# A change to a kernel

A Trainium2 kernel in raw Bass. Each change is traced through the code before it is run; then its result is given, and at the end why.

## The inputs

From the reference program:

~~~python
D_MODEL = 1024
BATCH = 1
SEQ = 512
DEPTH = 2
CHUNK = 64
HEAD_DIM = 64
N_HEADS = (D_MODEL // 2) // HEAD_DIM
N_KV_HEADS = N_HEADS // 4
Q_PER_KV = N_HEADS // N_KV_HEADS
ATTN_WIDTH = N_HEADS * HEAD_DIM
KV_WIDTH = N_KV_HEADS * HEAD_DIM
WINDOW = 128
WINDOW_CHUNKS = WINDOW // CHUNK
POOL_WINDOWS = (2, 4, 8, 16)
POOL_GROUPS = len(POOL_WINDOWS)
POOL_WIDTH = D_MODEL // 2
POOL_GROUP_DIM = POOL_WIDTH // POOL_GROUPS
D_FF = ((8 * D_MODEL // 3 + 255) // 256) * 256
IN_WIDTH = ATTN_WIDTH + 2 * KV_WIDTH + POOL_WIDTH + 2 * D_MODEL
ROPE_THETA = 10000.0
EPS = 1e-6
N_ADA = 9
kernel_name = "hybrid_swa_sink_pool_macaron_adaln"
_drawn_inputs = setup_inputs
def setup_inputs(seed: int = 0) -> dict:
    key = jax.random.key(seed)
    ks = jax.random.split(key, 20)
    f32 = jnp.float32
    def nrm(k, shape, scale):
        return jax.random.normal(k, shape, f32) * scale
    x = nrm(ks[0], (BATCH, SEQ, D_MODEL), 1.0)
    c = nrm(ks[1], (BATCH, D_MODEL), 1.0)
    start = jax.random.randint(ks[2], (BATCH, 1), 0, 64, dtype=jnp.int32) * CHUNK
    positions = start + jnp.arange(SEQ, dtype=jnp.int32)[None, :]
    return {
        "x": x,
        "c": c,
        "positions": positions,
        "w_ada": nrm(ks[3], (DEPTH, D_MODEL, N_ADA * D_MODEL), 0.5 * D_MODEL ** -0.5),
        "b_ada": nrm(ks[4], (DEPTH, N_ADA * D_MODEL), 0.02),
        "norm_g": 1.0 + nrm(ks[5], (DEPTH, 3, D_MODEL), 0.05),
        "w_ff1_up": nrm(ks[6], (DEPTH, D_MODEL, 2 * D_FF), D_MODEL ** -0.5),
        "w_ff1_down": nrm(ks[7], (DEPTH, D_FF, D_MODEL), D_FF ** -0.5),
        "w_in": nrm(ks[8], (DEPTH, D_MODEL, IN_WIDTH), D_MODEL ** -0.5),
        "q_norm_g": 1.0 + nrm(ks[9], (DEPTH, HEAD_DIM), 0.05),
        "k_norm_g": 1.0 + nrm(ks[10], (DEPTH, HEAD_DIM), 0.05),
        "sinks": nrm(ks[11], (DEPTH, N_HEADS), 0.5),
        "w_pool_grp": nrm(ks[12], (DEPTH, POOL_GROUPS, POOL_GROUP_DIM, POOL_GROUP_DIM), POOL_GROUP_DIM ** -0.5),
        "pool_scale": 1.0 + nrm(ks[13], (DEPTH, POOL_WIDTH), 0.1),
        "w_attn_o": nrm(ks[14], (DEPTH, ATTN_WIDTH, D_MODEL), ATTN_WIDTH ** -0.5),
        "w_pool_o": nrm(ks[15], (DEPTH, POOL_WIDTH, D_MODEL), POOL_WIDTH ** -0.5),
        "w_out": nrm(ks[16], (DEPTH, D_MODEL, D_MODEL), D_MODEL ** -0.5),
        "w_ff2_up": nrm(ks[17], (DEPTH, D_MODEL, 2 * D_FF), D_MODEL ** -0.5),
        "w_ff2_down": nrm(ks[18], (DEPTH, D_FF, D_MODEL), D_FF ** -0.5),
    }
def setup_inputs(seed=0):
    import zlib
    import numpy as np
    out = dict(_drawn_inputs(seed))
    spreads = {}
    factors = {'norm_g': 2.914, 'q_norm_g': 8.0, 'k_norm_g': 8.0, 'sinks': 8.0}
    for name, (base, spread) in spreads.items():
        noise = np.random.default_rng([zlib.crc32(name.encode()), seed]).standard_normal(out[name].shape)
        drawn = base * np.exp(spread * noise) if base else spread * noise
        out[name] = __import__('jax').numpy.asarray(drawn.astype(out[name].dtype))
    for name, factor in factors.items():
        out[name] = (out[name] * factor).astype(out[name].dtype)
    return out
~~~

## The kernel

This version passes the check below. Parts that the changes do not touch are left out, as marked.

~~~python
from contextlib import ExitStack
import numpy as np
import concourse.bass as bass
from concourse import mybir
F32 = mybir.dt.float32
F32R = mybir.dt.float32r
I32 = mybir.dt.int32
ALU = mybir.AluOpType
ACT = mybir.ActivationFunctionType
AX_X = mybir.AxisListType.X
P = 128
D = 1024
S = 512
DEPTH = 2
CHUNK = 64
# ... lines 16 to 19 left out
QPK = N_HEADS // N_KV
# ... lines 21 to 35 left out
STAGE_SLOTS, BANKS = 3, 5
STAGE_W = HALF_FT * 2 * P
HI_W = HALF_FT * P
AHEAD = 3
BLOCKS = 4
BLOCK_W = D // BLOCKS
START_TILES = 4
UNITS = 5
PLAIN = 4
FIRST_ORDER = (0, 2, 1, 3)
FF_TILES = 2 * HALF_FT + KT
# ... lines 47 to 52 left out
MIX_TILES = T_OUT + KT
# ... lines 54 to 56 left out
assert all(a + k == b for (a, k), (b, _) in zip(MIX_LOADS, MIX_LOADS[1:]))
TILES = 4 * FF_TILES + MIX_TILES
# ... lines 59 to 81 left out
FIRST = AHEAD
# ... lines 83 to 112 left out
def trunk(nc, x, c, positions, w_ada, b_ada, norm_g, w_ff1_up, w_ff1_down, w_in, q_norm_g, k_norm_g,
          sinks, w_pool_grp, pool_scale, w_attn_o, w_pool_o, w_out, w_ff2_up, w_ff2_down, consts, out):
    ctx = ExitStack()
    with ctx:
# ... lines 117 to 182 left out
        ones = at("ones", [P, 1], F32, region(32))
        rows = at("rows", [P, DEPTH, P], F32, r_g)
        c_rows = at("c_rows", [KT, P], F32, r_g + DEPTH * P * 4)
# ... lines 186 to 189 left out
        bias_t = at("bias_t", [P, START_TILES], F32, region(START_TILES * 4))
        x_ss = at("x_ss", [P, JT], F32, region(32))
        vec = at("vec", [P, DEPTH, N_ROWS], F32, region(DEPTH * N_ROWS * 4))
        lay = at("lay", [P, N_ROWS], F32, region(N_ROWS * 4))
        sink_all = at("sink_all", [P, DEPTH, 4], F32, region(DEPTH * 16))
# ... lines 195 to 219 left out
        bank = [ctx.enter_context(nc.psum_tensor(f"bank{i}", [P, S], F32)) for i in range(BANKS)]
        ps5, ps6, ps7 = [ctx.enter_context(nc.psum_tensor(f"ps{i}", [P, S], F32)) for i in (5, 6, 7)]
        def out_bank(t):
            return (ps5, ps6, ps7, bank[2], bank[0], bank[1])[t % OUT_BANKS]
# ... lines 224 to 227 left out
        def sem(name):
            return ctx.enter_context(nc.semaphore(name))
# ... lines 230 to 236 left out
        plain_used = sem("plain_used")
        bias_kept = sem("bias_kept")
        bias_summed = sem("bias_summed")
# ... lines 240 to 279 left out
        pads_zeroed = sem("pads_zeroed")
# ... lines 281 to 295 left out
        turned = sem("turned")
# ... lines 297 to 299 left out
        x_kept = sem("x_kept")
        x_kept_act = sem("x_kept_act")
# ... lines 302 to 312 left out
        def tiles_before(l, i, half=0):
            return l * TILES + (0, 2 * FF_TILES, 2 * FF_TILES + MIX_TILES)[i] + half * FF_TILES
# ... lines 315 to 325 left out
        def turn_sets(l, i, half):
            if half:
                return [range(FF_GROUPS)] if i == 0 else []
            return [range(1), range(1, FF_GROUPS)] if i == 0 or l < DEPTH - 1 else [range(1)]
        def turns_before(l, i, half=0):
            return 5 * l + (0, 3, 3)[i] + 2 * half
        def ff_pieces(l, i, half):
            if i == 0:
                return FF_ADA
            return (FF_ADA if l < DEPTH - 1 else KT) * (1 - half)
# ... lines 336 to 346 left out
        def depth(kind, n):
            if kind == "ff":
                return KT if n < 2 * HALF_FT or n >= FF_TILES else HALF_FT
            return QPK if T_Y <= n < T_OUT else KT
        def slot_of(kind, n):
            if kind == "first":
                return n % 2, 1, n // 2
            if kind == "ff" or n >= MIX_TILES:
# ... lines 355 to 362 left out
        def stage_tile(t, kind, n):
            s, _, j = slot_of(kind, n)
# ... lines 365 to 378 left out
        N_LATE = 16 * (2 * DEPTH + 1)
        block = ctx.enter_context(nc.Block())
        @block.sync
        def _(sp):
            def ff_half(l, i, half, up, down):
# ... lines 384 to 386 left out
                for n in range(FF_LOADS):
                    s = n % STAGE_SLOTS
                    dst = stage[s][:, :].rearrange("p (k c) -> p k c", c=2 * P)
                    early = l + i + half == 0 and n < STAGE_SLOTS
                    if not early:
                        last = 2 * n - 5 + (l + i + half == 0 and n == STAGE_SLOTS)
                        sp.wait_ge(tile_done, tiles_before(l, i, half) + last + DONE)
                        if l + i + half == 0 and n == STAGE_SLOTS:
                            sp.wait_ge(bias_summed, 1)
# ... lines 396 to 399 left out
                    else:
                        m = 2 * (n - HALF_FT)
                        sp.dma_start(dst[:, :, :], down_v[l, :, half * HALF_FT:(half + 1) * HALF_FT, m * P:(m + 2) * P]
# ... lines 403 to 409 left out
            def up_load(up_v, l, half, n):
                s = n % STAGE_SLOTS
                dst = stage[s][:, :].rearrange("p (k c) -> p k c", c=2 * P)
                at = (half * HALF_FT + n) * P
                for j in range(2):
                    sp.dma_start(dst[:, 0:KT, j * P:(j + 1) * P], up_v[l, :, :, at + j * D_FF:at + P + j * D_FF]
                                 ).then_inc(loaded[s], LOADED // 2)
            def unit_load(u):
                src = w_ada.rearrange("l (k p) n -> l p k n", p=P)
                for i, (v, b) in enumerate(unit_blocks(u)):
                    sp.dma_start(ada_block[unit_at(u) + i][:, :, :],
                                 src[0, :, :, v * D + b * BLOCK_W:v * D + (b + 1) * BLOCK_W]).then_inc(unit_in[u], 16)
            def first_load(j):
                up_v = w_ff1_up.rearrange("l (k p) n -> l p k n", p=P)
                dst = stage[j][:, 0:KT * 2 * P].rearrange("p (k c) -> p k c", c=2 * P)
                sp.dma_start(dst[:, :, :], up_v[0, :, :, j * D_FF:j * D_FF + 2 * P]).then_inc(loaded[j], LOADED)
            def ada_piece(l, i, half, a):
                g, k = divmod(a, KT)
                src = w_ada.rearrange("l (k p) n -> l k p n", p=P)
# ... lines 429 to 434 left out
                sp.dma_start(ada_stage[a % ADA_SLOTS][:, :], src[l + (i > 0 and g > 0), k, :, v * D:(v + 1) * D]
                             ).then_inc(ada_in[a % ADA_SLOTS], 16)
            def mix(l):
# ... lines 438 to 441 left out
                for n, (t, k) in enumerate(MIX_LOADS):
                    s = n % STAGE_SLOTS
                    dst = stage[s][:, 0:KT * 2 * P].rearrange("p (k c) -> p k c", c=2 * P)
# ... lines 445 to 449 left out
                    if t < T_K:
                        for j in range(2):
                            for g in range(N_KV):
                                col = Q_OFF + (g * QPK + t + j) * HEAD
                                for h in range(2):
                                    at = j * P + h * HEAD + g * HALF
                                    sp.dma_start(dst[:, :, at:at + HALF], in_v[l, :, :, col + h * HALF:col + (h + 1) * HALF]
                                                 ).then_inc(loaded[s], LOADED // 8)
                    elif t == T_K:
                        for g in range(N_KV):
                            for h in range(2):
                                at, col = h * HEAD + g * HALF, K_OFF + g * HEAD + h * HALF
                                sp.dma_start(dst[:, :, at:at + HALF], in_v[l, :, :, col:col + HALF]
                                             ).then_inc(loaded[s], LOADED // 8)
                        sp.dma_start(dst[:, :, P:2 * P], in_v[l, :, :, K_OFF + KV_W:K_OFF + 2 * KV_W]
                                     ).then_inc(loaded[s], LOADED // 2)
                    elif t < T_Y:
                        col = P_OFF + (t - T_P) * P
                        sp.dma_start(dst[:, :, 0:k * P], in_v[l, :, :, col:col + k * P]).then_inc(loaded[s], LOADED)
                    elif t < T_OUT:
                        m = (t - T_Y) // 2
                        for g in range(N_KV):
                            sp.dma_start(dst[g * HEAD:(g + 1) * HEAD, 0:QPK, 0:P],
                                         ao_v[l, g, :, :, m * P:(m + 1) * P]).then_inc(loaded[s], LOADED // 4)
                        sp.dma_start(dst[:, 0:4, P:2 * P], po_v[l, :, :, m * P:(m + 1) * P]
                                     ).then_inc(loaded[s], LOADED // 2)
                    else:
                        sp.dma_start(dst[:, :, :], out_v[l, :, :, (t - T_OUT) * P:(t - T_OUT + 2) * P]
# ... lines 478 to 492 left out
            for l in range(DEPTH):
# ... lines 494 to 505 left out
        def _(pool):
# ... lines 507 to 511 left out
            def window_sums(l, g):
# ... lines 513 to 515 left out
                src = pool_in[g % 2]
                for i in range(g + 1):
# ... lines 518 to 521 left out
                    nc.gpsimd.tensor_tensor(pool_s[i % 2][:, PAD:], src[:, PAD:], src[:, PAD - step:PAD + S - step],
                                            ALU.add).then_inc(pool_step, 1)
                    src = pool_s[i % 2]
            nc.gpsimd.memset(ones[:, :], 1.0).then_inc(pads_zeroed, 1)
# ... lines 526 to 529 left out
            for i in range(DEPTH):
# ... lines 531 to 533 left out
            for row, src in ((C_QG, q_norm_g), (C_KG, k_norm_g)):
                for i in range(DEPTH):
                    twice = src[i:i + 1, :].rearrange("o (h c) -> o h c", h=2).unsqueeze(2).to_broadcast([1, 2, N_KV, HALF])
                    pool.dma_start(rows[row:row + 1, i, :].rearrange("p (h g c) -> p h g c", h=2, g=N_KV), twice
                                  ).then_inc(consts_in, 16)
            pool.wait_ge(lo_ready, START_TILES)
            for l in range(DEPTH):
                for half in range(2):
                    for n in range(0 if l or half else START_TILES - AHEAD, FF_TILES):
                        low_part("ff", tiles_before(l, 0, half), n + AHEAD)
                for n in range(MIX_TILES):
                    if n == 1:
                        pool.wait_ge(hi_ready, tiles_before(l, 1) + AHEAD + 1)
                        for t in (*pool_in, *pool_s):
                            nc.gpsimd.memset(t[:, 0:PAD], 0.0).then_inc(pads_zeroed, 1)
                        pool.wait_ge(pads_zeroed, l * 4 + 5)
                    if T_P - 1 <= n < T_P + 3:
                        window_sums(l, n - T_P + 1)
                pool.wait_ge(lo_ready, tiles_before(l, 2) + AHEAD)
                for half in range(2):
                    for n in range(FF_TILES - AHEAD * (l == DEPTH - 1 and half == 1)):
                        low_part("ff", tiles_before(l, 2, half), n + AHEAD)
        @block.scalar
        def _(act):
            def round_weights(kind, tiles, loads, n):
                s, count, _ = slot_of(kind, n)
                act.wait_ge(loaded[s], LOADED * (loads + count))
                act.wait_ge(tile_done, tiles + n - BANKS + DONE)
                nc.scalar.activation(hi_tile(n, depth(kind, n)), stage_tile(stage, kind, n), ACT.Copy
                                     ).then_inc(hi_ready, 1)
            def square(e, step):
                m, frames = ((step, slice(0, S)) if step < KT - 2
                             else (KT - 2 + (step - KT) % 2, slice(0, FH) if step < KT else slice(FH, S)))
                act.wait_ge(x_updated, x_before(*divmod(e, 3)) - HX + step + 1)
                added = {KT - 1: KT - 2, KT: KT - 3, KT + 1: KT - 1}.get(step, step - 1)
                if added > 0:
                    act.wait_ge(squares_added, (KT - 1) * (e - 1) + added)
                nc.scalar.activation((squares if m else sq_sum)[:, frames], x_t[:, m, frames], ACT.Square
                                     ).then_inc(squared, 1)
            def square_tile(e, m):
                square(e, m)
                if m == KT - 1:
                    square(e, KT)
            def round_u(l, i):
                for q in range(U_STEPS):
                    h, k = divmod(q, KT)
                    if q == 3:
                        square(event(l, i), KT + 1)
                    act.wait_ge(xs_ready, (l * 3 + i) * U_STEPS + q + 1)
                    nc.scalar.activation(u_hi[:, k, h * FH:(h + 1) * FH], xs[:, q % XS_SLOTS, :], ACT.Identity,
                                         bias=shift_b[:, i, 0, k:k + 1]).then_inc(u_hi_ready, 1)
# ... lines 585 to 593 stand in the diff
                        act.wait_ge(tile_done, tiles + n + DONE)
                        if j >= 2:
                            act.wait_ge(product_ready, products_before(l, i, half) + j - 1)
                        bias = 0.0
                        if l + i + half == 0 and n < START_TILES:
                            act.wait_ge(bias_ready, 1)
                            bias = bias_t[:, n:n + 1]
                        nc.scalar.activation(silu[:, j % 2, :], bank[n % BANKS][:, :], ACT.Silu, bias=bias
                                             ).then_inc(silu_ready, 1)
                    if l + i + half == 0 and n == 2:
                        positions_load()
                    if l + i + half == 0 and n == 15:
                        act.wait_ge(setup_step, DEPTH + 8)
                        nc.scalar.activation(sin_t[:, :], angle[:, :], ACT.Sin).then_inc(act_step, 1)
                        nc.scalar.activation(cos_t[:, :], angle[:, :], ACT.Sin, scale=0.5).then_inc(act_step, 1)
                    if n >= 2 * HALF_FT and half == 1 and event(l, i) + 1 < 3 * DEPTH:
                        square_tile(event(l, i) + 1, n - 2 * HALF_FT)
            def positions_load():
                act.wait_ge(u_lo_ready, U_STEPS)
                act.dma_start(pos_i[:, :], positions[0].partition_broadcast(P)).then_inc(late_in, 16)
                with nc.allow_non_contiguous_dma(reason="eight sinks"):
                    for i in range(DEPTH):
# ... lines 616 to 631 left out
            def mix(l):
                tiles, loads = tiles_before(l, 1), loads_before(l, 1)
                for n in range(MIX_TILES):
                    if not T_P <= n < T_Y:
                        round_weights("mix", tiles, loads, n + AHEAD)
                    if n == T_P + 1:
                        for h in range(2):
                            act.wait_ge(v_turned, l * 2 + h + 1)
                            nc.scalar.activation(v_win[:, 4 * h:4 * h + 4, :].rearrange("p c d -> p (c d)"),
                                                 (ps6, ps7)[h][:, :], ACT.Copy).then_inc(v_kept, 1)
                    if T_P <= n < T_P + 4:
                        act.wait_ge(tile_done, tiles + n + DONE)
                        if n == T_P:
                            act.wait_ge(pads_zeroed, l * 4 + 5)
                        if n >= T_P + 2:
                            act.wait_ge(pool_grouped, l * 4 + n - T_P - 1)
                        nc.scalar.activation(pool_in[n % 2][:, PAD:], bank[n % BANKS][:, :], ACT.Copy
# ... lines 649 to 654 left out
                    if n < 5:
                        act.wait_ge(tile_done, tiles + n + DONE)
                        if n >= 2:
                            act.wait_ge(qk_summed, l * 5 + n - 1)
                        nc.scalar.activation(qk_sq[n % 2][:, :], bank[n % BANKS][:, :], ACT.Square).then_inc(qk_squared, 1)
                    if T_GA <= n < T_Y:
                        g = n - T_GA
                        act.wait_ge(tile_done, tiles + n + DONE)
                        dst = gate_a[:, g, :] if g < KT else gate_p[g - KT][:, :]
                        if 3 <= g < KT:
                            act.wait_ge(k_ready, 2 * (l + 1))
                        nc.scalar.activation(dst, bank[n % BANKS][:, :], ACT.Tanh, scale=0.5
# ... lines 667 to 669 left out
                    if T_P <= n < T_Y:
                        round_weights("mix", tiles, loads, n + AHEAD)
# ... lines 672 to 675 left out
            act.wait_ge(pads_zeroed, 1)
            nc.scalar.activation(x_ss[:, 0:1], ones[:, :], ACT.Silu).then_inc(table_ready, 1)
# ... lines 678 to 688 left out
            for j in (2, 3):
                act.wait_ge(turned, 2 * j + 2)
                nc.scalar.activation(x_t[:, 4:KT, j * P:(j + 1) * P],
                                     bank[(2 * j + 1) % 4][:, :].rearrange("p (m f) -> p m f", f=P), ACT.Copy
                                     ).then_inc(x_kept_act, 1)
            def first_weights(n):
                kind = "first" if n < START_TILES else "ff"
                s, count, _ = slot_of(kind, n)
                act.wait_ge(loaded[s], LOADED * count)
                nc.scalar.activation(hi_tile(n, KT), stage_tile(stage, kind, n), ACT.Copy).then_inc(hi_ready, 1)
            def plain_u(k):
                act.wait_ge(xs_ready, 2 * k + 2)
                nc.scalar.activation(u_hi[:, k, :], x_full(k)[:, :], ACT.Copy).then_inc(plain_hi, 1)
            def first_u(k):
                act.wait_ge(xs_ready, 2 * k + 2)
                if k < PLAIN:
                    act.wait_ge(first_vec, 9)
                    act.wait_ge(plain_used, 1)
                nc.scalar.activation(u_hi[:, k, :], x_full(k)[:, :], ACT.Identity, bias=shift_b[:, 0, 0, k:k + 1]
                                     ).then_inc(u_hi_ready, 2)
            plain_u(0)
            plain_u(1)
            first_weights(0)
            first_weights(2)
            plain_u(2)
            plain_u(3)
            first_weights(1)
            first_weights(3)
            for k in range(PLAIN, KT):
                first_u(k)
# ... lines 719 to 724 stand in the diff
                for half in range(2):
                    ff_half(l, 0, half)
                round_u(l, 1)
                mix(l)
                round_u(l, 2)
                for half in range(2):
                    ff_half(l, 2, half)
            for t in range(1, 2 * JT, 2):
                h, j = divmod(t, JT)
                act.wait_ge(turned, KT + t + 1)
                nc.scalar.activation(out_rows[:, j, h * D // 2:(h + 1) * D // 2], out_bank(t)[:, :], ACT.Copy
                                     ).then_inc(turned_kept_act, 1)
        @block.vector
        def _(dve):
            def rsqrt_step(count, src, columns, over, step):
                v, y, t = nw_v[:, columns], nw_y[:, columns], nw_t[:, columns]
                if step:
                    dve.wait_ge(newton, count + step)
                if step == 0:
                    ins = nc.vector.tensor_scalar(v, src, 1.0 / over, EPS, ALU.mult, ALU.add)
# ... lines 745 to 756 left out
            def low_part(kind, base, n):
                dve.wait_ge(hi_ready, base + (FIRST_ORDER[n] if kind == "first" else n) + 1)
# ... lines 759 to 788 left out
            def normalise(l, i, last_update=None):
                base = (l * 3 + i) * U_STEPS
                def scaled(q):
# ... lines 792 to 797 left out
                    nc.vector.scalar_tensor_tensor(xs[:, q % XS_SLOTS, :], x_t[:, k, frames], scale[:, i, k:k + 1],
                                                   (ps6, ps7)[h][:, frames], ALU.mult, ALU.mult).then_inc(xs_ready, 1)
# ... lines 800 to 821 left out
            def update_x(l, i, half, m, n, tiles):
                dve.wait_ge(tile_done, tiles + n + DONE)
                update(i, m, bank[n % BANKS], slice(0, S))
                if half == (i != 1) and m >= 2 and event(l, i) + 1 < 3 * DEPTH:
# ... lines 826 to 835 left out
            def close_first(l, i):
                e, last = event(l, i) + 1, event(l, i) + 1 == 3 * DEPTH
                for j in range(2):
                    dve.wait_ge(half_done, 6 * l + 2 * i + j + 1)
                    update(i, KT - 2 + j, bank[j], slice(0, FH))
                    if not last:
                        add_squares(e, KT - 3 + j)
            def close_second(l, i, j, done):
                dve.wait_ge(tile_done, done + j)
                update(i, KT - 2 + j, bank[BANKS - 2 + j], slice(FH, S))
# ... lines 846 to 886 left out
            def ff_half(l, i, half):
                tiles = tiles_before(l, i, half)
                count = products_before(l, i, half)
                for n in range(FF_TILES):
                    if n < 2 * HALF_FT and n % 2 == 1:
                        j = n // 2
                        dve.wait_ge(silu_ready, count + j + 1)
                        dve.wait_ge(tile_done, tiles + n + DONE)
                        if j:
                            dve.wait_ge(h_lo_ready, count + j)
                        if l + i + half == 0 and n < START_TILES:
                            if j == 0:
                                dve.wait_ge(bias_ready, 1)
                            ins = nc.vector.scalar_tensor_tensor(prod[:, j % 2, :], bank[n % BANKS][:, :], bias_t[:, n:n + 1],
                                                                 silu[:, j % 2, :], ALU.add, ALU.mult)
                        else:
                            ins = nc.vector.tensor_tensor(prod[:, j % 2, :], silu[:, j % 2, :], bank[n % BANKS][:, :], ALU.mult)
# ... lines 904 to 909 left out
                    if n >= 2 * HALF_FT and (half == 0 or n < FF_TILES - 2):
                        update_x(l, i, half, n - 2 * HALF_FT, n, tiles)
# ... lines 912 to 927 left out
            def read_tile(tiles, n, dst):
                dve.wait_ge(tile_done, tiles + n + DONE)
                nc.vector.tensor_copy(dst, bank[n % BANKS][:, :]).then_inc(mix_read, 1)
            def rotate(l, t):
                count = l * 15 + 3 * t
                g = C_KG if t == T_K else C_QG
                src = bank[t % BANKS]
# ... lines 935 to 937 left out
                nc.vector.scalar_tensor_tensor(rope_a[:, :], src[:, :], lay[:, g:g + 1], cos_t[:, :], ALU.mult, ALU.mult
                                               ).then_inc(rope_step, 1)
                for h in range(2):
                    to, other = slice(h * HEAD, (h + 1) * HEAD), slice((1 - h) * HEAD, (2 - h) * HEAD)
                    ins = nc.vector.scalar_tensor_tensor(rope_b[to, :], src[other, :], lay[other, g:g + 1], sin_t[other, :],
# ... lines 943 to 951 left out
            def qk_factors(l):
# ... lines 953 to 967 left out
                for h in range(2):
                    ins = nc.vector.tensor_copy(wide[:, h, :, :, :], y_k.to_broadcast([P, JT, N_KV, HALF]))
# ... lines 970 to 990 left out
            def attend(l, a):
# ... lines 992 to 1008 left out
                if a >= 2:
# ... lines 1010 to 1012 left out
                    for g in range(N_KV):
                        r = slice(g * HEAD, (g + 1) * HEAD)
                        o = ps7[r, g * 256:(g + 1) * 256].rearrange("p (t q) -> p t q", q=CHUNK)
                        dst = h_hi[r, 0:QPK, ch * CHUNK:(ch + 1) * CHUNK]
                        nc.vector.tensor_copy(dst, o).then_inc(attn_step, 1)
                        dve.wait_ge(attn_step, count + 2 * g + 1)
                        nc.vector.tensor_tensor(h_lo[r, LO:LO + QPK, ch * CHUNK:(ch + 1) * CHUNK], o, dst, ALU.subtract
                                                ).then_inc(attn_step, 1)
                if a < N_CHUNKS:
# ... lines 1022 to 1029 left out
                    nc.vector.tensor_tensor(p, p, inv_den[:, :].unsqueeze(2).to_broadcast([P, 4, w]), ALU.mult
                                            ).then_inc(soft_step, 1)
            def merged(l, n, tiles):
                m, which = divmod(n - T_Y, 2)
                count = (l * KT + m) * 4
                dve.wait_ge(tile_done, tiles + n + DONE)
                if which == 0:
# ... lines 1037 to 1040 left out
                    nc.vector.scalar_tensor_tensor(merge[:, 0, :], gate_a[:, m, :], 1.0, bank[n % BANKS][:, :],
                                                   ALU.add, ALU.mult).then_inc(mix_read, 1)
                    return
                nc.vector.scalar_tensor_tensor(merge[:, 1, :], gate_p[m][:, :], 1.0, bank[n % BANKS][:, :],
# ... lines 1045 to 1052 left out
            def mix(l):
                tiles = tiles_before(l, 1)
                dve.wait_ge(lo_ready, tiles + AHEAD)
                for n in range(MIX_TILES):
                    if not T_V <= n < T_Y:
                        low_part("mix", tiles, n + AHEAD)
# ... lines 1059 to 1068 left out
                    if n == T_V:
                        read_tile(tiles, n, v_t[:, :])
# ... lines 1071 to 1081 left out
                    if T_Y <= n < T_OUT:
                        merged(l, n, tiles)
                    if T_OUT <= n < MIX_TILES - 2:
                        update_x(l, 1, 0, n - T_OUT, n, tiles)
                    elif n == MIX_TILES - 2:
                        close_first(l, 1)
                    if T_V <= n < T_Y:
                        low_part("mix", tiles, n + AHEAD)
            def angle_step(step):
                dve.wait_ge(setup_step, DEPTH + step)
                if step == 0:
                    dve.wait_ge(late_in, N_LATE)
                    ins = nc.vector.tensor_copy(angle[:, :], pos_i[:, :])
                elif step == 1:
                    ins = nc.vector.tensor_scalar(angle[:, :], angle[:, :], consts_s[:, K_FREQ:K_FREQ + 1], None, ALU.mult)
                elif step == 2:
                    ins = nc.vector.tensor_scalar(turns[:, :], angle[:, :], float(1.0 / (2 * np.pi)), ROUND, ALU.mult, ALU.add)
                elif step == 3:
                    ins = nc.vector.tensor_scalar(turns[:, :], turns[:, :], ROUND, None, ALU.subtract)
                elif step < 7:
                    ins = nc.vector.scalar_tensor_tensor(angle[:, :], turns[:, :], -(TWO_PI_1, TWO_PI_2, TWO_PI_3)[step - 4],
                                                         angle[:, :], ALU.mult, ALU.add)
                else:
# ... lines 1105 to 1111 stand in the diff
                at = (N_ADA - 2) * KT
                bias = lay[:, C_ADA + at:C_ADA + at + 2 * KT].rearrange("p (v k) -> p v k", k=KT)
                if u == BLOCKS:
                    summed = ps5[:, 0:P].rearrange("p (k r) -> p k r", r=SQ)[:, :, 0]
                    nc.vector.tensor_tensor(shift_b[:, 0, 0, 0:PLAIN], summed, bias[:, 0, 0:PLAIN], ALU.add).then_inc(first_vec, 1)
                    return
                k = slice(2 * u, 2 * u + 2)
                if u < 2:
                    nc.vector.tensor_tensor(shift_b[:, 0, 1, k], ps5[:, 0:2], bias[:, 1, k], ALU.add).then_inc(first_vec, 1)
                else:
                    summed = ps5[:, 0:P].rearrange("p (v k r) -> p v k r", v=2, r=SQ)[:, :, :, 0]
                    nc.vector.tensor_tensor(shift_b[:, 0, :, k], summed, bias[:, :, k], ALU.add).then_inc(first_vec, 1)
                dve.wait_ge(first_vec, 2 * u + 1)
                nc.vector.scalar_tensor_tensor(scale[:, 0, k], shift_b[:, 0, 1, k], 1.0, lay[:, C_NORM + 2 * u:C_NORM + 2 * u + 2],
                                               ALU.add, ALU.mult).then_inc(first_vec, 1)
            def unit_xs(u):
                dve.wait_ge(first_vec, 2 * u + 2)
                for k in (2 * u, 2 * u + 1):
                    if k == 0:
                        dve.wait_ge(rstd_spread, 2)
                    if k == 4:
                        dve.wait_ge(x_kept_act, 2)
# ... lines 1134 to 1138 left out
            def first_low(k):
                dve.wait_ge(u_hi_ready, 2 * ((k - PLAIN) % KT) + 2)
                nc.vector.scalar_tensor_tensor(u_lo[:, k, :], x_full(k)[:, :], shift_b[:, 0, 0, k:k + 1], u_hi[:, k, :],
                                               ALU.add, ALU.subtract).then_inc(u_lo_ready, 2)
# ... lines 1143 to 1145 left out
            for g in (0, 1, 2, 3, 4, 6):
                j, h = divmod(g, 2)
                dve.wait_ge(turned, g + 1)
                nc.vector.tensor_copy(x_t[:, 4 * h:4 * h + 4, j * P:(j + 1) * P],
                                      bank[g % 4][:, :].rearrange("p (m f) -> p m f", f=P)).then_inc(x_kept, 1)
# ... lines 1151 to 1153 left out
            for l in range(DEPTH):
                dve.wait_ge(rows_turned, l + 1)
                nc.vector.tensor_copy(vec[:, l, :], (ps6, ps7)[l][:, 0:N_ROWS]).then_inc(setup_step, 1)
            dve.wait_ge(setup_step, DEPTH)
            nc.vector.tensor_copy(lay[:, :], vec[:, 0, :]).then_inc(vec_step, 1)
            unit_vectors(0)
            unit_xs(0)
            unit_vectors(1)
            plain_low(0)
            plain_low(1)
            unit_xs(1)
            plain_low(2)
            plain_low(3)
            for n in FIRST_ORDER:
                low_part("first", 0, n)
            for u in (2, 3):
                unit_vectors(u)
                unit_xs(u)
                first_low(2 * u)
                first_low(2 * u + 1)
            unit_vectors(4)
            first_low(0)
            dve.wait_ge(bias_summed, 1)
# ... lines 1177 to 1184 stand in the diff
                                        ).then_inc(setup_step, 1)
                nc.vector.tensor_tensor(cos_t[:, :], cos_t[:, :], cos_t[:, :], ALU.mult).then_inc(setup_step, 1)
                dve.wait_ge(setup_step, DEPTH + 10)
                nc.vector.tensor_scalar(cos_t[:, :], cos_t[:, :], -2.0, 1.0, ALU.mult, ALU.add).then_inc(setup_step, 1)
            def new_layer(l):
                nc.vector.tensor_copy(lay[:, :], vec[:, l, :]).then_inc(vec_step, 1)
                vectors(l, 0)
            for l in range(DEPTH):
                for half in range(2):
                    ff_half(l, 0, half)
                vectors(l, 1)
                to_next(l, 0, tiles_before(l, 1) - 2 + DONE)
                mix(l)
                vectors(l, 2)
                to_next(l, 1, tiles_before(l, 2) - 2 + DONE)
                for half in range(2):
                    ff_half(l, 2, half)
                if l < DEPTH - 1:
                    new_layer(l + 1)
                    to_next(l, 2, tiles_before(l + 1, 0) - 2 + DONE)
            for t in range(0, 2 * JT, 2):
                h, j = divmod(t, JT)
                if h:
                    close_second(DEPTH - 1, 2, j // 2, tiles_before(DEPTH, 0) - 2 + DONE)
# ... lines 1209 to 1212 left out
        def _(pe):
            mm = nc.tensor.matmul
            def tile(kind, base, n, rhs_hi, rhs_lo, before=None, middle=None, order=None):
# ... lines 1216 to 1220 left out
                for k in order:
                    if before:
                        before(k)
                    mm(bank[n % BANKS][:, :], hi[:, k, :], rhs_hi(k), start=(k == order[0]), stop=False)
                    mm(bank[n % BANKS][:, :], hi[:, k, :], rhs_lo(k), start=False, stop=False)
                    last = mm(bank[n % BANKS][:, :], lo[:, k, :], rhs_hi(k), start=False, stop=(k == order[-1]))
# ... lines 1227 to 1231 left out
            def close_tiles(kind, l, i, rhs_hi, rhs_lo, x_count, between=None):
                n_tiles, e = (FF_TILES if kind == "ff" else MIX_TILES), event(l, i) + 1
                end = tiles_before(*divmod(e, 3))
                for p in range(4):
# ... lines 1236 to 1240 left out
                    dst = bank[n % BANKS if h else j][:, frames]
# ... lines 1242 to 1245 left out
                    for k in range(k_n):
                        mm(dst, hi[:, k, :], rhs_hi(k)[:, frames], start=(k == 0), stop=False)
                        mm(dst, hi[:, k, :], rhs_lo(k)[:, frames], start=False, stop=False)
                        last = mm(dst, lo[:, k, :], rhs_hi(k)[:, frames], start=False, stop=(k == k_n - 1))
                        if e < 3 * DEPTH and p == 2 and k == SUM_K:
                            norm_sum(e, 0)
                        if e < 3 * DEPTH and p == 3 and k == SPREAD_K:
# ... lines 1253 to 1256 left out
            def norm_sum(e, h):
                pe.wait_ge(squares_added, (KT - 1) * (e - 1) + KT - 2 + h)
                for j in (2 * h, 2 * h + 1):
                    mm(ps5[:, j:j + 1], sq_sum[:, j * P:(j + 1) * P], ones[:, :], start=(j == 2 * h), stop=False,
                       skip_group_check=True)
                pe.wait_ge(squared, HX * (e - 1) + KT + 2 * h)
                for j in (2 * h, 2 * h + 1):
                    last = mm(ps5[:, j:j + 1], squares[:, j * P:(j + 1) * P], ones[:, :], start=False, stop=True,
                              skip_group_check=True)
                last.then_inc(norm_summed, 1)
            def norm_spread(l, i, h):
                pe.wait_ge(newton, newton_before(norm_call(l, i, h) + 1))
                for j in (2 * h, 2 * h + 1):
                    last = mm((ps6, ps7)[h][:, j * P:(j + 1) * P], nw_y[:, j:j + 1].to_broadcast([P, P]), ident,
                              start=True, stop=True)
                last.then_inc(rstd_spread, 1)
            def first_tiles(l, i, kind):
# ... lines 1274 to 1277 left out
                for h in range(2):
                    frames = slice(h * FH, (h + 1) * FH)
                    for k in range(KT):
                        step = (l * 3 + i) * U_STEPS + h * KT + k + 1
                        pe.wait_ge(u_hi_ready, step)
                        for n in range(FIRST):
                            hi, lo = hi_tile(n, KT), stage_tile(w_lo, kind, n)
                            mm(bank[n][:, frames], hi[:, k, :], u_hi[:, k, frames], start=(k == 0), stop=False)
                            mm(bank[n][:, frames], lo[:, k, :], u_hi[:, k, frames], start=False, stop=False)
                        pe.wait_ge(u_lo_ready, step)
                        for n in range(FIRST):
                            last = mm(bank[n][:, frames], hi_tile(n, KT)[:, k, :], u_lo[:, k, frames], start=False,
# ... lines 1290 to 1301 left out
            def ff_half(l, i, half):
# ... lines 1303 to 1305 left out
                def one(n):
# ... lines 1307 to 1313 left out
                    if l + i + half == 0 and n == START_TILES:
                        tile("ff", base, n, *u_parts(), before=shifted, order=(4, 5, 6, 7, 0, 1, 2, 3))
                    elif n < 2 * HALF_FT:
                        tile("ff", base, n, *u_parts())
                    else:
                        tile("ff", base, n, *h_parts(),
# ... lines 1320 to 1323 left out
                for n in range(FIRST if l or i or half else START_TILES, FF_TILES - 2 * half):
# ... lines 1325 to 1327 left out
            def qk_sum(l, t):
                pe.wait_ge(qk_squared, l * 5 + t + 1)
                for j in range(JT):
                    last = mm(ps5[32 * j:32 * j + 32, 0:P], heads_of(t), qk_sq[t % 2][:, j * P:(j + 1) * P],
                              start=(t == 0), stop=(t == 4))
                last.then_inc(qk_summed, 1)
            def turn_qk(l):
                pe.wait_ge(qk_kept, l + 1)
                for c in range(2):
                    for h in range(2):
                        last = mm(ps5[h * HEAD:(h + 1) * HEAD, (1 + c) * P:(2 + c) * P], qk_rows[:, c * CHUNK:(c + 1) * CHUNK],
                                  ident, start=True, stop=True)
                last.then_inc(qk_turned, 1)
            def turn_v(l):
                pe.wait_ge(mix_read, l * READS + 1)
                for h in range(2):
                    for c in range(4 * h, 4 * h + 4):
                        first = max(c - 1, 0) * CHUNK
                        last = nc.tensor.transpose((ps6, ps7)[h][:, (c % 4) * P:(c % 4 + 1) * P],
                                                   v_t[:, first:first + P], ident)
                    last.then_inc(v_turned, 1)
            def spread_k(l):
                pe.wait_ge(k_widened, l + 1)
                pe.wait_ge(v_kept, l * 2 + 2)
                for j in range(JT):
                    last = mm(ps6[:, j * P:(j + 1) * P], rstd_b[:, j * P:(j + 1) * P], ident, start=True, stop=True)
                last.then_inc(k_spread, 1)
            def group_pool(l, g):
# ... lines 1356 to 1360 left out
                mm(ps5[:, :], pool_w[:, g, :], pool_in[g % 2][:, PAD:], start=True, stop=True).then_inc(pool_grouped, 1)
            def attend(l, a):
                if a >= 2:
# ... lines 1364 to 1367 left out
                    mm(ps7[:, :], v_win[:, ch, :], probs_t[:, :], start=True, stop=True).then_inc(attended, 1)
# ... lines 1369 to 1376 left out
                if a < N_CHUNKS:
# ... lines 1378 to 1384 left out
                    for b in range(4):
                        g, pair = divmod(b, 2)
                        last = mm(ps5[:, b * P:b * P + keys], q_rot[:, a, 2 * pair:2 * pair + 2, :],
# ... lines 1388 to 1423 left out
                        before = lambda k: pe.wait_ge(merge_step, (l * KT + k + 1) * 4)
                    tile("mix", base, n, *rhs, before=before, middle=middle)
                    if 3 <= n <= 5:
                        qk_sum(l, (1, 3, 4)[n - 3])
                    if n == T_P:
                        turn_qk(l)
                    if T_P + 2 <= n <= T_P + 5:
                        group_pool(l, n - T_P - 2)
                    if ATT0 <= n < ATT0 + N_CHUNKS + 2:
                        attend(l, n - ATT0)
            def turn_x(j):
                pe.wait_ge(x_in[j], 16)
                for h in range(2):
                    g = 2 * j + h
                    if g >= 4:
                        pe.wait_ge(x_kept, g - 3)
                    for m in range(4):
                        last = nc.tensor.transpose(bank[g % 4][:, m * P:(m + 1) * P],
                                                   x_rows[:, j, (4 * h + m) * P:(4 * h + m + 1) * P], ident)
                    last.then_inc(turned, 1)
            def unit_sums(u):
# ... lines 1445 to 1451 stand in the diff
                        a, b = divmod(j, 2)
                        k, half, src = (2 * step + b, a, ada_block[u]) if u < 2 else (step, b, ada_block[unit_at(u) + a])
                        last = mm(dst[32 * j:32 * j + 32, 0:P], c_act[:, k:k + 1].to_broadcast([P, 32]),
                                  src[:, k, half * P:(half + 1) * P], start=(step == 0), stop=(step == steps - 1))
                last.then_inc(block_done, 1)
            def unit_turn(u):
                pe.wait_ge(block_kept, u + 1)
                if u:
                    pe.wait_ge(first_vec, 2 * u - 1)
                if u < 2:
                    last = mm(ps5[:, 0:2], block_rows[u % 2][:, :], consts_s[:, K_PAIR:K_PAIR + 2], start=True, stop=True)
                else:
                    last = nc.tensor.transpose(ps5[:, 0:P], block_rows[u % 2][:, :], ident)
                last.then_inc(block_turned, 1)
            def idle_products(count):
                for _ in range(count):
                    mm(bank[3][:, 0:P], ident, ident, start=True, stop=True)
            def plain_products(tiles, ks):
                for k in ks:
                    for part, ready in ((u_hi, plain_hi), (u_lo, plain_lo)):
                        pe.wait_ge(ready, k + 1)
                        for n in tiles:
                            if k == 0 and part is u_hi:
                                pe.wait_ge(hi_ready, FIRST_ORDER[n] + 1)
                            mm(bank[n][:, :], hi_tile(n, KT)[:, k, :], part[:, k, :], start=(k == 0 and part is u_hi), stop=False)
            def plain_low_products(n):
                pe.wait_ge(lo_ready, FIRST_ORDER[n] + 1)
                for k in range(PLAIN):
                    last = mm(bank[n][:, :], stage_tile(w_lo, "first", n)[:, k, :], u_hi[:, k, :], start=False, stop=False)
                return last
            def late_products(b, after):
                done = 0
                for k in (2 * b, 2 * b + 1):
                    pe.wait_ge(u_hi_ready, 2 * (k - PLAIN) + 2)
                    for n in range(START_TILES):
                        mm(bank[n][:, :], hi_tile(n, KT)[:, k, :], u_hi[:, k, :], start=False, stop=False)
                        mm(bank[n][:, :], stage_tile(w_lo, "first", n)[:, k, :], u_hi[:, k, :], start=False, stop=False)
                        done += 2
                        if done in after:
                            after[done]()
                    pe.wait_ge(u_lo_ready, 2 * (k - PLAIN) + 2)
                    for n in range(START_TILES):
                        last = mm(bank[n][:, :], hi_tile(n, KT)[:, k, :], u_lo[:, k, :], start=False, stop=(k == KT - 1))
                        if k == KT - 1:
                            last.then_inc(tile_done, 1)
            def shift_bias():
                pe.wait_ge(first_vec, 9)
                pe.wait_ge(block_kept, UNITS)
                for k in range(PLAIN):
                    for part in range(2):
                        for n in range(START_TILES):
                            w = hi_tile(n, KT).bitcast(F32) if part == 0 else stage_tile(w_lo, "first", n).bitcast(F32)
                            last = mm(ps7[32 * n:32 * n + 32, 0:P], shift_b[:, 0, 0, k:k + 1].to_broadcast([P, 32]), w[:, k, :],
                                      start=(k + part == 0), stop=(k == PLAIN - 1 and part == 1))
                last.then_inc(bias_summed, 1)
            def bias_turn():
# ... lines 1508 to 1513 stand in the diff
                turn_x(j)
            pe.wait_ge(consts_in, N_CONSTS)
            pe.wait_ge(pads_zeroed, 1)
# ... lines 1517 to 1546 stand in the diff
            def ff(l, i, between=None):
                for half in range(2):
                    ff_half(l, i, half)
                close_tiles("ff", l, i, *h_parts(), x_before(l, i, 1), between)
            def turn_out(p):
                for t in {1: range(0, 4), 2: range(4, 6), 3: range(6, 8)}[p]:
                    h, j = divmod(t, JT)
                    if t in (0, 4, 6):
                        pe.wait_ge(x_updated, x_before(DEPTH, 0) - {0: 4, 4: 2, 6: 0}[t])
                    if t >= OUT_BANKS:
                        pe.wait_ge((turned_kept, turned_kept_act)[t % 2], (t - OUT_BANKS) // 2 + 1)
                    for m in range(4):
                        last = nc.tensor.transpose(out_bank(t)[:, m * P:(m + 1) * P],
                                                   x_t[:, 4 * h + m, j * P:(j + 1) * P], ident)
                    last.then_inc(turned, 1)
            for l in range(DEPTH):
                if l:
                    first_tiles(l, 0, "ff")
                ff(l, 0)
                first_tiles(l, 1, "mix")
                mix(l)
                close_tiles("mix", l, 1, *u_parts(), x_before(l, 1))
                first_tiles(l, 2, "ff")
                ff(l, 2, turn_out if l == DEPTH - 1 else None)
# ... lines 1571 to 1585 left out
~~~

## The check

Each version is built for the chip and then run in the instruction-level simulator with its race detector on. The run must end, and the outputs must be finite and agree with the reference within bounds. A version can fail by a data race, a semaphore race, a deadlock, NaN or inf, wrong values, a read of memory that it has not written, or a refusal by the build. The simulator fills memory that was never written with NaN and refuses most reads of bytes that still belong to an earlier tile. The race detector takes semaphore waits and drains, with what follows from them, as order. Queue order serves between TensorE's matmuls and transposes, except in the row-tile case below; on another engine it does not order a compute instruction's write after an earlier compute instruction's read, whatever the distance. It also counts as data races, when nothing orders them, two engines on one PSUM bank and 32-partition quadrant, reads included; two matmuls from different row tiles of one tiling mode into one bank and quadrant; and two Pool instructions in which different Q7 cores both read or both write the same 16 partitions, the cores being counted from each operand's start partition. A wait on an engine's compute instruction covers its earlier compute instructions. Most reads of SBUF or PSUM bytes last written under another tensor's name are refused, padding included.

## Change 1, to the kernel above

~~~diff
--- before.py
+++ after.py
@@ -585,9 +585,7 @@
             def ff_half(l, i, half):
                 tiles, loads = tiles_before(l, i, half), loads_before(l, i, half)
                 for n in range(FF_TILES):
-                    if tiles + n + AHEAD == START_TILES + 1:
-                        act.wait_ge(bias_summed, 1)
-                    if START_TILES < tiles + n + AHEAD < DEPTH * TILES:
+                    if START_TILES + 1 < tiles + n + AHEAD < DEPTH * TILES:
                         round_weights("ff", tiles, loads, n + AHEAD)
                     if n < 2 * HALF_FT and n % 2 == 0:
                         j = n // 2
@@ -719,6 +717,8 @@
             first_weights(START_TILES)
             for k in range(PLAIN):
                 first_u(k)
+            act.wait_ge(bias_summed, 1)
+            round_weights("ff", 0, 0, START_TILES + 1)
             for l in range(DEPTH):
                 if l:
                     round_u(l, 0)
@@ -1105,7 +1105,7 @@
                     ins = nc.vector.tensor_scalar(angle[:, :], angle[:, :], SIN_MAX, -SIN_MAX, ALU.min, ALU.max)
                 ins.then_inc(setup_step, 1)
             def unit_vectors(u):
-                src = (ps7, bank[4])[u % 2][:, 0:P]
+                src = (bank[4], ps7)[u % 2][:, 0:P]
                 dve.wait_ge(block_done, u + 1)
                 nc.vector.tensor_copy(block_rows[u % 2][:, :], src).then_inc(block_kept, 1)
                 dve.wait_ge(block_turned, u + 1)
@@ -1177,8 +1177,8 @@
             nc.vector.tensor_copy(block_rows[1][:, :], ps7[:, 0:P]).then_inc(bias_kept, 1)
             first_low(1)
             first_low(2)
+            first_low(3)
             bias_column()
-            first_low(3)
             def angles_done():
                 dve.wait_ge(act_step, 3)
                 nc.vector.tensor_scalar(sin_t[:, :], sin_t[:, :], consts_s[:, K_SIGN:K_SIGN + 1], None, ALU.mult
@@ -1445,7 +1445,7 @@
                 pe.wait_ge(unit_in[u], 16 * len(unit_blocks(u)))
                 if u >= 2:
                     pe.wait_ge(block_kept, u - 1)
-                dst = (ps7, bank[4])[u % 2]
+                dst = (bank[4], ps7)[u % 2]
                 steps = KT // 2 if u < 2 else KT
                 for step in range(steps):
                     for j in range(4):
@@ -1508,6 +1508,10 @@
                 pe.wait_ge(bias_kept, 1)
                 nc.tensor.transpose(ps5[:, 0:P], block_rows[1][:, :], ident).then_inc(bias_turned, 1)
             pe.sem_inc(tile_done, BANKS)
+            pe.wait_ge(pads_zeroed, 1)
+            warm = ones[:, 0:1].to_broadcast([P, P])
+            for _ in range(18):
+                mm(bank[3][:, 0:P], warm, warm, start=True, stop=True)
             pe.wait_ge(c_in, 32)
             nc.tensor.transpose(ps5[:, 0:KT], c_rows[:, :], ident[0:KT, 0:KT]).then_inc(c_turned, 1)
             for j in range(JT):
@@ -1517,30 +1521,29 @@
             for l in range(DEPTH):
                 nc.tensor.transpose((ps6, ps7)[l][:, 0:N_ROWS], rows[0:N_ROWS, l, :], ident[0:N_ROWS, 0:N_ROWS]
                                     ).then_inc(rows_turned, 1)
-            pe.wait_ge(x_kept, 6)
-            pe.wait_ge(x_kept_act, 2)
-            idle_products(4)
             pe.wait_ge(act_step, 1)
+            unit_sums(0)
             pe.wait_ge(setup_step, DEPTH)
             pe.wait_ge(newton, newton_before(2))
             for j in range(JT):
                 last = mm(ps6[:, j * P:(j + 1) * P], nw_y[:, j:j + 1].to_broadcast([P, P]), ident, start=True, stop=True)
             last.then_inc(rstd_spread, 2)
-            unit_sums(0)
             unit_turn(0)
             unit_sums(1)
             unit_turn(1)
-            idle_products(6)
+            pe.wait_ge(x_kept, 6)
+            pe.wait_ge(x_kept_act, 2)
+            idle_products(10)
             plain_products((0,), (0, 1))
             plain_products((2,), (0, 1))
             plain_products((0, 2), (2, 3))
             plain_products((1, 3), range(PLAIN))
-            for n in FIRST_ORDER:
-                last = plain_low_products(n)
-                if n == 1:
-                    unit_sums(2)
-            last.then_inc(plain_used, 1)
+            unit_sums(2)
+            plain_low_products(0)
             unit_turn(2)
+            plain_low_products(2)
+            plain_low_products(1)
+            plain_low_products(3).then_inc(plain_used, 1)
             late_products(2, {6: lambda: unit_sums(3), 8: lambda: unit_turn(3)})
             late_products(3, {6: lambda: unit_sums(4), 8: lambda: unit_turn(4)})
             shift_bias()
~~~

### Trace

1. The hunks, in order.
   - H1 (Activation, `ff_half`): drops the `bias_summed` wait and the rounding of tile 5.
   - H2 (Activation, before the layer loop): adds `act.wait_ge(bias_summed, 1)` and `round_weights("ff", 0, 0, START_TILES + 1)`.
   - H3 (DVE, `unit_vectors`): source becomes `(bank[4], ps7)[u % 2]`.
   - H4 (DVE): `first_low(3)` moves ahead of `bias_column()`.
   - H5 (PE, `unit_sums`): destination gets the same swap.
   - H6 (PE): adds a `pads_zeroed` wait and 18 products of broadcast `ones` into bank[3].
   - H7 (PE): `unit_sums(0)` moves ahead of the `setup_step` and `newton` waits. The `x_kept` and `x_kept_act` waits move behind `unit_turn(1)`. Idle products become 10, and `unit_sums(2)`, `unit_turn(2)` and the low products are reordered.

2. H1 and H2, trips by hand. With `tiles` = 0, n = 0 and 1 give 3 and 4, which neither version rounds. At n = 2 the sum is 5, rounded before and excluded now by `START_TILES + 1 <`. At n = 3 the sum is 6, rounded in both. Later halves have sums far above 5, so each tile is rounded once. The order of `hi_ready` stays 4, 5, 6, with tile 4 coming from `first_weights(START_TILES)`.

3. Can the earlier tile 5 block Activation for ever? It waits for its stage load. `slot_of` is partly left out, but the "ff" loads carry two tiles each (`2 * P` columns), so tiles 4 and 5 share load 2. Load 2 is early (`n < STAGE_SLOTS`) and `first_weights(4)` already waited for it. The second wait is `tile_done >= 0 + 5 - 5 + DONE`, tile 0, signalled in `late_products(3, ...)`. `bias_summed` comes from `shift_bias`, which needs `first_vec` 9 and `block_kept` 5, both DVE increments of `unit_vectors`. The late products need `u_hi_ready` for k = 4..7, issued by Activation before the new wait. No Silu of `ff_half` is needed for any of these, so there is no cycle.

4. Does rounding tile 5 overwrite weights still being read? `shift_bias` reads `hi_tile(0..3)` and the low tiles. Its last matmul increments `bias_summed`, which precedes the rounding. The plain and late products on those tiles were issued earlier on PE, and a wait on an engine's compute instruction covers its earlier compute instructions. Closed by `act.wait_ge(bias_summed, 1)`.

5. H3 and H5, bank walk: units 0..4 now use bank[4], ps7, bank[4], ps7, bank[4]. Writer and reader swap alike.
   - Unit 0 in bank[4]: the x transposes use `bank[g % 4]`, banks 0..3, so nothing earlier touches bank[4] in the printed lines.
   - Unit 1 in ps7: layer 1's rows were transposed there and are read by the DVE copy into `vec`. PE passes `pe.wait_ge(setup_step, DEPTH)` before `unit_sums(1)`.
   - Units 2, 3 and 4 wait for `block_kept` 1, 2 and 3, which are the reads of units 0, 1 and 2 from the same banks.

6. What follows in those banks? `shift_bias` writes ps7, last read for unit 3 (`block_kept` 4). Tile 4 writes bank[4], last read for unit 4 (`block_kept` 5). `pe.wait_ge(block_kept, UNITS)` in `shift_bias` precedes both on PE. Both begin with `start=True`, so stale written-bits are cleared. The Trainium skill's PSUM page forbids two engines on one bank and quadrant at once; these waits keep PE and DVE apart.

7. H4. Does `first_low(3)` need anything after the bias? It waits for `u_hi_ready` 2 * 7 + 2 = 16, given by Activation's `first_u(3)`, which precedes the new `bias_summed` wait and needs only `xs_ready`, `first_vec` 9 and `plain_used`. PE's `bias_turn` waits for `bias_kept`, incremented before `first_low(1)`. Its call site and the body of `bias_column` are left out. Since the old DVE order put `bias_column` before `first_low(3)`, moving the independent `first_low(3)` earlier adds no need on PE. The first Silu of Activation's `ff_half` still waits for `bias_ready`, and the DVE product's `bias_ready` wait stays.

8. H6. `ones` is [P, 1] F32, written by the Pool memset, the first visible Pool instruction, with `pads_zeroed` 1. Later increments of that semaphore also come from Pool, so one engine feeds the count. `ones[:, 0:1].to_broadcast([P, P])` is a step-0 read of 128 columns. As stationary it has the form of `nw_y[:, j:j+1].to_broadcast([P, P])`. As moving operand it is a plain SBUF read with partitions from dim 0, within 512 columns, both sides F32. The output is 128 fp32 values in one bank with `start=True, stop=True`. The Trainium skill states no limit that a zero step breaks; the builder's own view of a broadcast moving operand cannot be traced further.

9. Who touches bank[3] after the warm products? Group g = 3 transposes into it from PE, full 128 rows in both cases, and queue order serves between TensorE instructions. No other engine reads bank[3] until `turned` 4, an increment behind all of them.

10. H7, `unit_sums(0)` early. It needs `c_act`; `pe.wait_ge(act_step, 1)` still stands before it. It needs `unit_in[0]`, a sync load whose position is left out. `block_done` 1 now comes sooner, and DVE still runs its `vec` copies first. Then `unit_turn(0)` writes ps5; the transposed c there was read before `act_step` 1, and `block_kept` 1 is waited for.

11. Were the moved `x_kept` waits guarding anything in between? Between the old and new places PE writes bank[4], ps6, ps5 and ps7. ps6 is guarded by `setup_step`. Banks 0..3, read by the x copies, are next written by `idle_products(10)` in bank[3] and by `plain_products`, and both waits, 6 and 2, precede them. Closed by `pe.wait_ge(x_kept, 6)` and `pe.wait_ge(x_kept_act, 2)`.

12. Order 2 of the units. `unit_sums(2)` now precedes all low products. It waits for `block_kept` 1 and `unit_in[2]`. `unit_turn(2)` waits for `block_kept` 3 and `first_vec` 3. DVE reaches that copy after its four `low_part("first", ...)`, which need `hi_ready` 1..4, all issued by Activation before `first_u(4)`. Previously PE demanded `lo_ready` 4 before `unit_turn(2)`, so those low parts never depended on that turn, and no semaphore is incremented by `plain_low_products(0)`, `(2)` or `(1)`. DVE then waits for `block_turned` 3, given by `unit_turn(2)`. No cycle. ps5's earlier contents, unit 1, were read at `first_vec` 3.

13. Does `plain_used` still cover everything? The low products run 0, 2, 1, 3 with `lo_ready` waits 1, 2, 3, 4, matching `FIRST_ORDER`. The increment rides the last matmul of tile 3, behind every plain read of `u_hi` and `u_lo`. `first_u(0..3)` waits for it, and DVE's `first_low(0)` follows through `u_hi_ready`. Unit 2's group in bank[4] does not disturb the open groups in banks 0..3, since `start` clears only its own bank.

14. Weighing: no fault was met. The riskiest new accesses are the swapped banks, closed by `pe.wait_ge(block_kept, UNITS)` for ps7 and tile 4's bank[4]; next is the early rounding of tile 5, closed by the `bias_summed` wait. What remains open is the left-out sync order and the acceptance of a broadcast moving operand. The forecast is that the version passes.

Verdict before the run: it passes the check (chance of passing: 88 in 100).

### Result

The version passed the check. It also gave the right result on a Trainium2 chip.

## Why change 1 passed

A near version failed with a data race:

~~~text
PsumBankConflict: PSUM bank conflict (core 0): PE WRITE(bank3) and the earlier Activation READ(bank3) both use PSUM bank 3, partitions 0-31, and nothing orders them: the earlier instruction is Activation instruction #10 and engine PE is only synchronized with Activation instructions through #8.
Prior Instruction I-1510 : ACT Activation wait:S[turned]>=8 out=[dt.float32@x_t_60_set+2432:[[4096, 128], [512, 4], [1, 128]]] in=[dt.float32@bank3_set:[[512, 128], [1, 512]], 0, 1, 0] func=ActivationFunctionType.Copy  update:S[x_kept_act]++1
[cut]
~~~

From that version to this one:

~~~diff
--- before.py
+++ after.py
@@ -1532,4 +1532,6 @@
             unit_sums(1)
             unit_turn(1)
+            pe.wait_ge(x_kept, 6)
+            pe.wait_ge(x_kept_act, 2)
             idle_products(10)
             plain_products((0,), (0, 1))
~~~

The easiest place to break is bank[3] between the x copies and the idle products. Activation's last x copy (j = 3) waits `turned` 2 * 3 + 2 = 8 and reads `bank[(2 * j + 1) % 4]`, which is bank[3]. PE then writes bank[3] in `idle_products(10)`.

The change moves `pe.wait_ge(x_kept, 6)` and `pe.wait_ge(x_kept_act, 2)` behind `unit_turn(1)`, still ahead of that call. `x_kept_act` reaches 2 only when the j = 3 copy completes.

The near version lacks exactly these two lines. Its message names that copy: `wait:S[turned]>=8`, an Activation read of bank 3, out offset 2432 = 4 * 512 + 3 * 128. PE was synchronized with Activation only through #8, while the copy is #10. The PE instruction is not named; likely it is the first idle product, since the later plain products wait for `plain_hi`, which Activation increments after the copy.

The deciding rule is in the check and the message: two engines on one PSUM bank and quadrant need an order, reads included. The PSUM page says the same of the chip.

Between the old and new place of the waits PE writes only bank[4], ps5, ps6 and ps7, so the wait could move. The swapped unit banks are held by `pe.wait_ge(setup_step, DEPTH)` for unit 1 in ps7, by `block_kept` u - 1 from unit 2 on, and by `pe.wait_ge(block_kept, UNITS)` for what follows.

The trace in hindsight. Step 11 decided it: it names both moved waits and the bank[3] write behind them, the place where the near version failed. Steps 5, 6, 12 and 13 recount correctly: `block_kept` 1, 2, 3 for units 2, 3, 4; `first_vec` 3 before `unit_turn(2)`; `lo_ready` 1, 2, 3, 4 for tiles 0, 2, 1, 3. The result settles the doubt of step 8: the broadcast `warm` moving operand was accepted, and the version was also right on a chip. Among the steps that leaned on left-out lines: 3 (`slot_of`), 4 (`hi_tile`), 7 (`bias_column` and the call of `bias_turn`), 10 (the sync load order and the read of the transposed c before `act_step` 1), and 12 (the sync load order).

To carry over. When PSUM waits are moved later in a PE stream, list every bank that PE writes between the old and new place, check that other waits hold those banks, then check that the moved waits still precede the first write, idle products included, to a bank whose reads by another engine they cover.
